# A change to a kernel

A Trainium2 kernel in raw Bass. Each change is traced through the code before it is run; then its result is given, and at the end why.

## The inputs

From the reference program:

~~~python
D_MODEL = 1024
BATCH = 1
SEQ = 512
DEPTH = 2
DEC_BATCH = 8
DEC_SEQ = 1
PAST_LEN = 4096
PAGE_SIZE = 128
N_EVEN = (DEPTH + 1) // 2
N_ODD = DEPTH // 2
D_A = D_MODEL // 2
D_B = D_MODEL // 2
N_HEADS = 8
HEAD_DIM = D_A // N_HEADS
N_KV_HEADS = 2
Q_PER_KV = N_HEADS // N_KV_HEADS
IDX_HEADS = 8
IDX_DIM = 64
TOPK_MAX = 256
Q_BLOCK = 128
N_BUCKETS = 32
REL_MAX_EXACT = N_BUCKETS // 2
REL_MAX_DIST = 128
RG_BLOCKS = 8
RG_BLOCK = D_B // RG_BLOCKS
RG_CONV = 4
RG_C = 8.0
D_C = D_MODEL
CHUNK = 128
C_GROUPS = 8
C_GROUP_DIM = D_C // C_GROUPS
D_FF = 256 * ((8 * D_MODEL // 3 + 255) // 256)
FFN_CONV = 3
EPS = 1e-6
AB_SPLITS = (N_HEADS * HEAD_DIM, N_KV_HEADS * HEAD_DIM, N_KV_HEADS * HEAD_DIM,
             IDX_HEADS * IDX_DIM, IDX_DIM, IDX_HEADS, D_B, D_B)
P_AB = sum(AB_SPLITS)
kernel_name = 'hybrid_dsa_rglru_gmlp_step'
~~~

The reference program's inputs, by name, type and shape:

~~~text
x_prompt: float32 [1, 512, 1024]
x_sample: float32 [8, 1, 1024]
cache_k: float32 [1, 320, 128, 2, 64]
cache_v: float32 [1, 320, 128, 2, 64]
cache_idx_k: float32 [1, 320, 128, 64]
state_rglru_h: float32 [1, 8, 512]
state_rglru_conv: float32 [1, 8, 3, 512]
state_ffn_conv: float32 [2, 8, 2, 2816]
page_table: int32 [8, 32]
norm_mix: float32 [2, 1024]
norm_ffn: float32 [2, 1024]
norm_final: float32 [1024]
rel_bias: float32 [32, 8]
w_in_ab: float32 [1, 1024, 2376]
w_out_ab: float32 [1, 1024, 1024]
rg_conv_w: float32 [1, 4, 512]
rg_conv_b: float32 [1, 512]
rg_wa: float32 [1, 8, 64, 64]
rg_ba: float32 [1, 512]
rg_wx: float32 [1, 8, 64, 64]
rg_bx: float32 [1, 512]
rg_lambda: float32 [1, 512]
w_in_c: float32 [1, 1024, 2048]
b_in_c: float32 [1, 2048]
sgu_norm: float32 [1, 1024]
sgu_w: float32 [1, 8, 128, 128]
sgu_b: float32 [1, 8, 128]
w_out_c: float32 [1, 1024, 1024]
ffn_w_up: float32 [2, 1024, 5632]
ffn_conv_w: float32 [2, 3, 2816]
ffn_conv_b: float32 [2, 2816]
ffn_w_down: float32 [2, 2816, 1024]
~~~

## The kernel

This version passes the check below. Parts that the changes do not touch are left out, as marked.

~~~python
import math
from contextlib import ExitStack
import numpy as np
import concourse.bass as bass
from concourse import mybir
ACT = mybir.ActivationFunctionType
ALU = mybir.AluOpType
AX = mybir.AxisListType
F32 = mybir.dt.float32
F32R = mybir.dt.float32r
BF16 = mybir.dt.bfloat16
I32 = mybir.dt.int32
P = 128
D = 1024
KT_D = D // P
SEQ, DEC = 512, 8
T = SEQ + DEC
HT = T // 2
EPS = 1e-6
D_FF = 2816
NF = D_FF // P
# ... lines 22 to 24 left out
S0, G0 = {}, {}
_s = _g = 0
for _n, _groups, _per in STAGES:
    S0[_n], G0[_n] = _s, _g
# ... lines 29 to 39 left out
GW = 2 + SEQ + 3 * DEC
def vec_columns():
    at, out = 0, {}
# ... lines 43 to 51 left out
        self.eng, self.sem, self.base, self.n = eng, sem, 0, 0
# ... lines 53 to 63 left out
def build_step(nc, ins, outs):
# ... lines 65 to 67 left out
    with ExitStack() as ctx:
        sem = lambda name: ctx.enter_context(nc.semaphore(name))
        base = 16512
        limit = nc.sbuf_usable_end
        def at(name, shape, dt, offset):
            size = int(np.prod(shape[1:])) * (2 if dt == BF16 else 4)
            assert offset % 32 == 0 and offset + size <= limit, (name, offset, size, limit)
            return nc.alloc_sbuf_tensor_at(name, shape, dt, offset=offset)
# ... lines 76 to 80 left out
        o_tmp = o_h + 2 * NF * T * 4
        o_const = o_tmp + 16640
        res = at("res", [P, KT_D, T], F32, o_res)
        xh = at("xh", [P, KT_D, T], F32R, o_xn)
        xl = at("xl", [P, KT_D, T], F32R, o_xn + KT_D * T * 4)
        w_raw = [at(f"w_raw{i}", [P, 8, 256], F32, o_raw + i * SLAB * 4) for i in range(2)]
        w_h = [at(f"w_h{i}", [P, 8, 256], F32R, o_whl + i * SLAB * 4) for i in range(2)]
        w_l = [at(f"w_l{i}", [P, 8, 256], F32R, o_whl + (2 + i) * SLAB * 4) for i in range(2)]
        hh = at("hh", [P, NF, T], F32R, o_h)
# ... lines 90 to 102 stand in the diff
        o_st = o_const + 1024 + (NVEC * 4 + 31) // 32 * 32
        st = at("st", [P, NF, DEC, 2], F32, o_st)
        ost = at("ost", [P, NF, 2 + 2 * DEC], F32, o_st + 1408)
# ... lines 106 to 108 left out
        qt = at("qt", [P, 4, T], F32, o); o += 8320
        o_qi = o
        qit = at("qit", [P, 4, T], F32, o); o += 8320
        relu_b = [at(f"relu{i}", [P, SEQ], F32, o + 2048 * i) for i in range(3)]
        sw = at("sw", [P, NT, 8], F32, o + 6144); o += 8192
        kid = at("kid", [P, T], F32, o); o += 2080
        kt = at("kt", [P, T], F32, o); o += 2080
        vt = at("vt", [P, T], F32, o); o += 2080
        o_wi = o
        wit = at("wit", [8, T], F32, o); o += 2080
# ... lines 119 to 121 left out
        gg = at("gg", [P, 4, T], F32, o); o += 8320
# ... lines 123 to 151 left out
        before = at("before", [P, P], F32, o); o += 512
# ... lines 153 to 188 left out
        vtc = at("vtc", [P, KT_D, T], F32, o); o += 16640
        ut = at("ut", [P, KT_D, T], F32, o); o += 16640
# ... lines 191 to 196 left out
        yt = at("yt", [P, KT_D, T], F32, o_h)
        ps = ctx.enter_context(nc.psum_tensor("ps", [P, 8, 512], F32))
# ... lines 199 to 207 stand in the diff
        d_x, d_c, d_vec, d_tab, d_scr, d_f0, d_sgu = (sem("d_x"), sem("d_c"), sem("d_vec"), sem("d_tab"),
                                                      sem("d_scr"), sem("d_f0"), sem("d_sgu"))
# ... lines 210 to 220 left out
        gelu_b = sem("gelu_b")
# ... lines 222 to 245 left out
        ats_done = sem("ats_done")
        vtr, vev, mix_mm, z_done, wm_done = sem("vtr"), sem("vev"), sem("mix_mm"), sem("z_done"), sem("wm_done")
# ... lines 248 to 254 stand in the diff
        def grp(parity, tile):
            return ps[:, 4 * parity + 2 * tile:4 * parity + 2 * tile + 2, 0:HT]
        def head_of(m):
            return m // 2 + 4 * (m % 2)
        FILL = {"in_ab": 0, "out_ab": 1, "up0": 2, "in_c": 3, "out_c": 4, "up1": 5}
# ... lines 260 to 269 left out
        def _(sp):
            sp.dma_start(res[:], x_t).then_inc(d_x, 16)
            sp.dma_start(vecs[:], vec).then_inc(d_vec, 16)
            sp.dma_start(st[:], ffn0[0]).then_inc(d_st, 16)
            def load(s, slot, n=8):
                sp.dma_start(w_raw[slot][:, 0:n, :],
                             wstream[s, :, 0:n * 256].rearrange("p (k c) -> p k c", c=256)).then_inc(landed[slot], 16)
            for s in range(10):
                if s >= 2:
# ... lines 279 to 286 stand in the diff
            sp.wait_ge(hst_done, 1)
            sp.dma_start(h_o, hst[:]).then_inc(d_out, 16)
            sp.dma_start(c_o, cst[:]).then_inc(d_out, 16)
            sp.wait_ge(pv_mm, DEC - 1)
            for s in (10, 11):
                load(s, s % 2)
            def load_loop(first, n):
                with sp.Fori(0, n // 2) as i:
                    for r in range(2):
                        s = first + r + i * 2
                        sp.wait_ge(w_hi, s - 1)
                        sp.wait_ge(w_lo, s - 1)
# ... lines 299 to 325 left out
        def _(act):
            ch = Chain(act, astep)
            for dst, src, s in ((ident, c_ident, d_c), (relt, rel, d_tab), (dist, c_dist, d_tab),
                                (flip, c_flip, d_tab), (sdist, c_sdist, d_tab), (pt, pages, d_pt),
                                (bits, c_bits, d_pt), (h0s, h0, d_rgs)):
                act.dma_start(dst[:], src).then_inc(s, 16)
            def split(s, slot, n=8):
                act.wait_ge(landed[slot], 16 * (s // 2 + 1) if isinstance(s, int) else s)
                act.activation(w_h[slot][:, 0:n, :], w_raw[slot][:, 0:n, :], ACT.Copy).then_inc(w_hi, 1)
            def squares(n, g, done):
                return act.activation((acc if g == 0 else sq)[:], res[:, 2 * g:2 * g + 2, :], ACT.Square).then_inc(done, 1)
# ... lines 337 to 343 stand in the diff
                act.activation(xh[:, k, :], source, ACT.Copy).then_inc(x_hi, 1)
            act.wait_ge(d_x, 16)
            for g in range(4):
                if g >= 2:
                    act.wait_ge(acc_done, g - 1)
# ... lines 349 to 351 left out
            for k in range(KT_D):
                fill_high(0, k, xn[k % 3][:], xn_done, k + 1)
            def evac_ab(g):
# ... lines 355 to 377 stand in the diff
                ch.link(act.activation(fneg[:, 0:512], ps[0:8, 4, :], ACT.Copy, scale=-1.0))
                ch.link(act.activation(fneg[:, 512:640], ps[0:8, 5, 0:128], ACT.Copy, scale=-1.0))
                act.dma_start(scratch.ap(), fneg[:]).then_inc(d_scr, 16)
                act.wait_ge(sb_mm, 1)
                act.activation(sbias[:].rearrange("p t h -> p (t h)"), ps[:, 6, 0:NT * 8], ACT.Copy,
                               scale=-1.0).then_inc(sb_ev, 1)
                act.wait_ge(d_scr, 16)
                act.dma_start(tabf[:], bass.AP(scratch.ap().tensor, 0, [[1, P], [640, 8], [1, SEQ]])).then_inc(d_scr, 16)
            def table(m):
                act.wait_ge(tab_mm, m + 1)
                act.activation(tab[:, m, :], ps[:, 4 + m % 2, :], ACT.Copy).then_inc(tab_ev, 1)
            def relu(i):
                nk = P * (i // 8 + 2)
# ... lines 391 to 394 left out
            def evac_unit(u):
                act.wait_ge(tr_done, u + 1)
                if u < NUNITS_I:
                    if u >= 4:
                        act.wait_ge(sc_unit, u - 3)
                    dst, src = ikt[u % 4], ps[:, 4 + u % 2, :]
                else:
# ... lines 402 to 404 left out
                    dst, src = kts[v % 8], ps[:, u % 4, :]
# ... lines 406 to 461 left out
            for i in range(32):
                nk = P * (i // 8 + 1)
# ... lines 464 to 466 left out
                act.activation(pr[i % 2][:, 0:nk], lg[i % 2][:, 0:nk], ACT.Exp, scale=-1.0,
                               bias=nmin[:, i % 2:i % 2 + 1],
# ... lines 469 to 481 left out
            act.activation(atr[:, :, 3 * P:4 * P], ps[:, 5, :].rearrange("p (j c) -> p j c", j=4),
                           ACT.Copy).then_inc(at_ev, 1)
# ... lines 484 to 490 left out
            for k in range(4):
                fill_high(1, 4 + k, atr[:, k, :], ats_done, 2)
            def split_next(s, n=8):
# ... lines 494 to 531 stand in the diff
                name = f"down{layer}"
                for q in range(12):
# ... lines 534 to 547 stand in the diff
            down_stage(0, 2)
            act.dma_start(wm[:], sgu_w).then_inc(d_sgu, 16)
# ... lines 550 to 568 stand in the diff
                if g == 5:
                    norm_root(3)
            for k in range(KT_D):
                act.wait_ge(vtr, k + 1)
                act.activation(vnat[:, k, :], ps[:, k % 4, :], ACT.Copy).then_inc(vev, 1)
                if k >= 1:
                    fill_high(4, k - 1, zz[(k - 1) % 2][:], z_done, k)
# ... lines 576 to 594 stand in the diff
                        out = [ps[:, 4 * parity + 2 * t + h, 0:HT] for h in range(2)]
                        hi = [xhi[:, k0 + k, h * HT:(h + 1) * HT] for h in range(2)]
                        lo = [xlo[:, k0 + k, h * HT:(h + 1) * HT] for h in range(2)]
                        for h in range(2):
                            pe.matmul(out[h], wh, hi[h], start=(first and k == 0), stop=False)
                            pe.matmul(out[h], wh, lo[h], start=False, stop=False)
                        for h in range(2):
# ... lines 602 to 609 stand in the diff
                for h in range(2):
                    for t in range(2):
                        ins = pe.matmul(stat_ps(n)[:, h, :], ones[:], acc[:, t, h * HT:(h + 1) * HT],
                                        start=(t == 0), stop=(t == 1))
                ins.then_inc(stat_mm, 1)
            pe.wait_ge(setup_v, 2)
            stats(0, (acc_done, 3))
            def bias_products():
                pe.wait_ge(d_tab, 64)
                pe.wait_ge(d_c, 16)
                pe.wait_ge(rms_done, 1)
# ... lines 621 to 636 left out
            def index_product(i):
# ... lines 638 to 645 stand in the diff
                    pe.wait_ge(relu_done, i - 3)
                pe.matmul(ps[:, 4 + i % 4, 0:P * (blk + 1)], qit[rows_, h // 2, blk * P:(blk + 1) * P],
                          kid[rows_, 0:P * (blk + 1)], start=True, stop=True).then_inc(idx_mm, 1)
# ... lines 649 to 704 left out
            for g in range(10):
                slot = g % 2
# ... lines 707 to 713 stand in the diff
                        wh = w_h[slot][:, k, t * P:(t + 1) * P]
                        wl = w_l[slot][:, k, t * P:(t + 1) * P]
# ... lines 716 to 719 left out
                        for h in range(2):
                            ins = pe.matmul(ps[:, 2 * t + h, 0:HT], wl, xh[:, k, h * HT:(h + 1) * HT], start=False,
                                            stop=(k == 7))
# ... lines 723 to 730 stand in the diff
            for n in range(8):
# ... lines 732 to 841 left out
            pe.wait_ge(pv_ev, DEC)
# ... lines 843 to 864 stand in the diff
                        q = r % 3
                        if q == 0:
# ... lines 867 to 887 stand in the diff
                    pe.wait_ge(vnorm, k + 1)
# ... lines 889 to 893 left out
                if k >= 1:
# ... lines 895 to 898 left out
                    for n in range(NCH):
                        ins = pe.matmul(ps[:, 4 + j % 4, n * P:(n + 1) * P], vnat[:, j, n * P:(n + 1) * P], wm[:, j, :],
# ... lines 901 to 909 stand in the diff
            tt, ts, stt = dve.tensor_tensor, dve.tensor_scalar, dve.scalar_tensor_tensor
            def split(s, slot, n=8):
# ... lines 912 to 914 left out
            def add_squares(n, g, ready, value):
                dve.wait_ge(ready, value)
                if g >= 2:
                    dve.wait_ge(acc_done, 3 * n + g - 1)
# ... lines 919 to 925 stand in the diff
                for k in range(KT_D):
                    if k >= 3:
                        dve.wait_ge(x_lo, 8 * fill + k - 2)
                    stt(xn[k % 3][:], res[:, k, :], col(gains[0], gains[1] + k), rstd[:], ALU.mult, ALU.mult)\
                        .then_inc(xn_done, 1)
# ... lines 931 to 938 left out
            ts(rows[:], pt[:], 4.0, col("row_mod4", 0), ALU.mult, ALU.add).then_inc(rows_done, 1)
            def evac_ab(g):
# ... lines 941 to 961 stand in the diff
                    if q % 16 == 0:
# ... lines 963 to 966 left out
                    if q % 16 == 15:
                        ts(pick[blk][:], pick[blk][:], -3.2e38, BIG, ALU.is_ge, ALU.mult).then_inc(topk_done, 1)
            def accumulate(i):
# ... lines 970 to 973 left out
                if h == 0:
                    ts(pick[blk][:], r, w, None, ALU.mult).then_inc(score_acc, 1)
                else:
                    dve.wait_ge(score_acc, i)
                    stt(pick[blk][:], r, w, pick[blk][:], ALU.mult, ALU.add).then_inc(score_acc, 1)
            def sample_operands():
# ... lines 980 to 985 left out
                tt(mrow[0:8, :].rearrange("p (b h) -> p b h", h=8),
# ... lines 987 to 994 stand in the diff
                ins.then_inc(q_ready, 1)
            def decay_constants():
                L = [lamt[:, n, :] for n in range(8)]
                lam = vecs[:, VC["rg_lam"]:VC["rg_lam"] + 4]
                stt(L[0], lam, -1.0, lam, ALU.mult, ALU.max).then_inc(sp_z, 1)
                dve.wait_ge(sp_e, 1)
                ts(L[2], L[1], 1.0, None, ALU.add).then_inc(sp_z, 1)
# ... lines 1002 to 1009 left out
                ch.link(ts(L[5], lam, -1.0, 0.0, ALU.mult, ALU.max))
                ch.link(tt(L[4], L[4], L[5], ALU.add))
# ... lines 1012 to 1019 stand in the diff
                    for tap in range(4):
                        w = col("rg_w", 4 * tap + j)
                        for part in range(2):
                            dst = xc[:, j, 0:SEQ] if part == 0 else xc[:, j, SEQ:T]
# ... lines 1024 to 1041 left out
            for g in range(10):
# ... lines 1043 to 1063 left out
                for half in range(2):
# ... lines 1065 to 1067 left out
                    for b in range(DEC):
                        if sample_scored(b) == 2 * g + half:
                            last = score(b)
                evac_ab(g)
                if g >= 4:
                    topk_rounds(q, rounds[g][2])
# ... lines 1074 to 1080 stand in the diff
            def logits_in(b):
                dve.wait_ge(sl_mm, b + 1)
                tt(sl[:, b, :, :], ps[:, 4 + b % 2, 0:NT * 8].rearrange("p (t h) -> p t h", h=8), sbias[:],
                   ALU.add).then_inc(sl_done, 1)
# ... lines 1085 to 1087 left out
            def rg_share(j):
# ... lines 1089 to 1091 left out
                stt(th[:, j, :], th[:, j, :], 2.0, q1[:, j, :], ALU.mult, ALU.mult).then_inc(e_done, 1)
# ... lines 1093 to 1131 left out
            def p_logits(i):
                nk = P * (i // 8 + 1)
# ... lines 1134 to 1139 left out
            def p_turned(i):
                nk = P * (i // 8 + 1)
# ... lines 1142 to 1208 left out
            def add_group(name, g):
                dve.wait_ge(slab_done, S0[name] + (g + 1) * (3 if name[:4] == "down" else 1))
                for t in range(2):
# ... lines 1212 to 1229 stand in the diff
                with dve.Fori(0, NF // 2) as i:
                    ch.enter(i, 4)
                    for r in range(2):
# ... lines 1233 to 1239 stand in the diff
                        n = GW - 2
                        ch.link(ts(t1[:], gbuf[r][:, 0:n], w[0], bias, ALU.mult, ALU.add))
# ... lines 1242 to 1284 stand in the diff
                    dve.wait_ge(x_lo, 32 + k - 1)
                ts(z[:, SEQ:T], vtc[:, k, SEQ:T], sw0[:, k:k + 1], sb0[:, k:k + 1], ALU.mult, ALU.add)
                dve.wait_ge(mix_mm, k + 1)
                ch.link(tt(z[:, 0:SEQ].rearrange("p (n t) -> p n t", n=NCH),
# ... lines 1289 to 1299 stand in the diff
        def _(pool):
            def fill_low(fill, k, source, ready, value):
                pool.wait_ge(x_hi, 8 * fill + k + 1)
                pool.tensor_tensor(xl[:, k, :], source, xh[:, k, :].bitcast(F32), ALU.subtract).then_inc(x_lo, 1)
# ... lines 1304 to 1330 left out
            pool.memset(wax[:], 0.0).then_inc(wax0, 1)
# ... lines 1332 to 1339 stand in the diff
            for j in range(4):
# ... lines 1341 to 1344 left out
            pool.wait_ge(slab_done, 10)
# ... lines 1346 to 1376 left out
            for i in range(32):
# ... lines 1378 to 1380 left out
                pool.tensor_tensor(bm[i % 2][:, 0:P * (blk + 1)], tab[:, m, SEQ - P - P * blk:SEQ], pick[blk][:],
                                   ALU.add).then_inc(bm_done, 1)
# ... lines 1383 to 1385 left out
                    gather(vg, cache_v, b, s_v)
# ... lines 1387 to 1395 stand in the diff
                    pool.wait_ge(d_f0, 16)
                for r in range(2):
                    pool.memset(gbuf[r][:, 0:2], 0.0).then_inc(gbuf_free, 1)
                with pool.Fori(0, NF // 2) as i:
                    for r in range(2):
                        g = G0[f"up{layer}"] + r + i * 2
                        f = layer * NF + r + i * 2
                        trip = gbuf[r][:, 2 + SEQ:].rearrange("p (b c) -> p b c", c=3)
# ... lines 1404 to 1410 stand in the diff
                        pool.tensor_copy(ost[:, bass.ds(r + i * 2, 1), 2:].rearrange("p a (b c) -> p (a b) c", c=2),
# ... lines 1412 to 1418 stand in the diff
            for k in range(KT_D):
# ... lines 1420 to 1426 stand in the diff
    def bucket(n):
# ... lines 1428 to 1436 left out
    before = np.triu(np.ones((P, P), np.float32), 1)
# ... lines 1438 to 1440 left out
def kernel(**a):
# ... lines 1442 to 1444 left out
    def tiles(w):
# ... lines 1446 to 1460 left out
    def up(w):
# ... lines 1462 to 1467 left out
    ident, flip, before, dist, sdist, bits, mod4 = shape_constants()
# ... lines 1469 to 1492 left out
    arrays, ins, outs = {}, [], []
# ... lines 1494 to 1511 left out
~~~

## The check

Each version is built for the chip and then run in the instruction-level simulator with its race detector on. The run must end, and the outputs must be finite and agree with the reference within bounds. A version can fail by a data race, a semaphore race, a deadlock, NaN or inf, wrong values, a read of memory that it has not written, or a refusal by the build. The simulator fills memory that was never written with NaN and refuses most reads of bytes that still belong to an earlier tile. The race detector takes semaphore waits and drains, with what follows from them, as order. Queue order serves between TensorE's matmuls and transposes, except in the row-tile case below; on another engine it does not order a compute instruction's write after an earlier compute instruction's read, whatever the distance. It also counts as data races, when nothing orders them, two engines on one PSUM bank and 32-partition quadrant, reads included; two matmuls from different row tiles of one tiling mode into one bank and quadrant; and two Pool instructions in which different Q7 cores both read or both write the same 16 partitions, the cores being counted from each operand's start partition. A wait on an engine's compute instruction covers its earlier compute instructions. Most reads of SBUF or PSUM bytes last written under another tensor's name are refused, padding included.

## Change 1, to the kernel above

~~~diff
--- before.py
+++ after.py
@@ -90,13 +90,12 @@
         hl = at("hl", [P, NF, T], F32R, o_h + NF * T * 4)
         sq = at("sq", [P, 2, T], F32, o_tmp)
         acc = at("acc", [P, 2, T], F32, o_tmp + 4160)
-        rstd = at("rstd", [P, T], F32, o_tmp + 8320)
-        xn = [at(f"xn{i}", [P, T], F32, o_tmp + 10400 + 2080 * i) for i in range(3)]
+        xn = [at(f"xn{i}", [P, T], F32, o_tmp + 8320 + 2080 * i) for i in range(3)]
+        rstd = at("rstd", [P, T], F32, o_tmp + 14560)
         gbuf = [at(f"gbuf{i}", [P, GW], F32, o_tmp + 2176 * i) for i in range(2)]
         t1 = at("t1", [P, GW - 2], F32, o_tmp + 4352)
         t2 = at("t2", [P, GW - 2], F32, o_tmp + 6528)
-        gel = at("gel", [P, GW - 2], F32, o_tmp + 8704)
-        hf = [at(f"hf{i}", [P, T], F32, o_tmp + 10880 + 2080 * i) for i in range(2)]
+        hf = [at(f"hf{i}", [P, T], F32, o_tmp + 8704 + 2080 * i) for i in range(2)]
         ident = at("ident", [P, P], F32, o_const)
         ones = at("ones", [P, P], F32, o_const + 512)
         vecs = at("vecs", [P, NVEC], F32, o_const + 1024)
@@ -199,9 +198,10 @@
         scratch = nc.dram_tensor("bias_by_distance", (8, 640), F32)
         landed = [sem(f"slab_landed{i}") for i in range(2)]
         w_hi, w_lo, slab_done = sem("w_hi"), sem("w_lo"), sem("slab_done")
-        act_free, dve_free = sem("act_free"), sem("dve_free")
+        a_free, b_free = sem("a_free"), sem("b_free")
         xn_done, x_hi, x_lo = sem("xn_done"), sem("x_hi"), sem("x_lo")
         h_hi, h_lo = sem("h_hi"), sem("h_lo")
+        h_ready = sem("h_ready")
         conv_done, gel_done, st_in, gbuf_free = sem("conv_done"), sem("gel_done"), sem("st_in"), sem("gbuf_free")
         sq_done, acc_done, stat_mm, rms_done, rstd_done = (sem("sq_done"), sem("acc_done"), sem("stat_mm"),
                                                            sem("rms_done"), sem("rstd_done"))
@@ -248,7 +248,10 @@
         vnorm = sem("vnorm")
         y_done = sem("y_done")
         def stat_ps(n):
-            return ps[:, 6:8, 0:HT] if n == 0 else ps[:, 0:2, 0:HT]
+            b = {0: 6, 3: 0, 5: 0}.get(n, 4)
+            return ps[:, b:b + 2, 0:HT]
+        def norm_tile(n):
+            return xn[0] if n == 3 else rstd
         block = ctx.enter_context(nc.Block())
         col = lambda name, n: vecs[:, VC[name] + n:VC[name] + n + 1]
         halves = lambda a: a.rearrange("p (h c) -> p h c", h=2)
@@ -279,8 +282,8 @@
                     sp.wait_ge(w_hi, s - 1)
                     sp.wait_ge(w_lo, s - 1)
                 load(s, s % 2)
-            sp.wait_ge(act_free, 4)
-            sp.wait_ge(dve_free, 4)
+            sp.wait_ge(a_free, 4)
+            sp.wait_ge(b_free, 4)
             sp.dma_start(k_o, kt[:]).then_inc(d_out, 16)
             sp.dma_start(v_o, vt[:]).then_inc(d_out, 16)
             sp.dma_start(ki_o, kid[0:64, :]).then_inc(d_out, 16)
@@ -337,7 +340,7 @@
             def norm_root(n):
                 act.wait_ge(stat_mm, n + 1)
                 act.wait_ge(setup_v, 2)
-                return act.activation(halves(rstd[:]), stat_ps(n), ACT.Sqrt, scale=1.0 / D,
+                return act.activation(halves(norm_tile(n)[:]), stat_ps(n), ACT.Sqrt, scale=1.0 / D,
                                       bias=epsc[:]).then_inc(rms_done, 1)
             def fill_high(fill, k, source, ready, value):
                 act.wait_ge(ready, value)
@@ -355,23 +358,23 @@
                 act.wait_ge(half_done, g + 1)
                 a = grp(0, 0)
                 if g == 0:
-                    act.activation(halves(kid[:]), a, ACT.Copy).then_inc(act_free, 1)
+                    act.activation(halves(kid[:]), a, ACT.Copy).then_inc(a_free, 1)
                 elif g in (1, 2):
-                    act.activation(halves(qit[:, 2 * g - 2, :]), a, ACT.Copy).then_inc(act_free, 1)
+                    act.activation(halves(qit[:, 2 * g - 2, :]), a, ACT.Copy).then_inc(a_free, 1)
                 elif g == 3:
-                    act.activation(halves(vt[:]), a, ACT.Copy).then_inc(act_free, 1)
+                    act.activation(halves(vt[:]), a, ACT.Copy).then_inc(a_free, 1)
                 elif g in (4, 5):
-                    act.activation(halves(qt[:, 2 * g - 8, :]), a, ACT.Copy, scale=-0.125).then_inc(act_free, 1)
+                    act.activation(halves(qt[:, 2 * g - 8, :]), a, ACT.Copy, scale=-0.125).then_inc(a_free, 1)
                 elif g in (6, 7):
                     j = 2 * g - 12
                     act.activation(xr[:, j, 3:3 + HT], a[:, 0, :], ACT.Copy)
                     act.activation(xr[:, j, 3 + HT:3 + SEQ], a[:, 1, 0:SEQ - HT], ACT.Copy)
                     act.activation(xr[:, j, 3 + SEQ:].rearrange("p (b c) -> p b c", c=4)[:, :, 3],
-                                   a[:, 1, SEQ - HT:HT], ACT.Copy).then_inc(act_free, 1)
+                                   a[:, 1, SEQ - HT:HT], ACT.Copy).then_inc(a_free, 1)
                 else:
-                    act.activation(halves(gg[:, 2 * g - 16, :]), a, ACT.Gelu_apprx_tanh).then_inc(act_free, 1)
+                    act.activation(halves(gg[:, 2 * g - 16, :]), a, ACT.Gelu_apprx_tanh).then_inc(a_free, 1)
             def gelu_of(g):
-                act.wait_ge(dve_free, g + 1)
+                act.wait_ge(b_free, g + 1)
                 act.activation(gg[:, 2 * g - 15, :], gg[:, 2 * g - 15, :], ACT.Gelu_apprx_tanh).then_inc(gelu_b, 1)
             def bias_tables():
                 act.wait_ge(f_mm, 1)
@@ -494,38 +497,36 @@
                 if s + 2 < NSLABS:
                     act.wait_ge(slab_done, s + 1)
                     split(s + 2, s % 2, n)
-            def out_stage(name, norm):
-                for g in range(4):
-                    if g < 3:
-                        split_next(S0[name] + g)
-                    act.wait_ge(dve_free, G0[name] + g + 1)
-                    if g >= 2:
-                        act.wait_ge(acc_done, 3 * norm + g - 1)
-                    squares(norm, g, act_free)
+            def fill_scaled(norm, fill, tiles):
+                for k in tiles:
+                    fill_high(fill, k, xn[k % 3][:], xn_done, 8 * (norm if norm < 3 else norm - 1) + k + 1)
+            def group_squares(name, norm, g):
+                act.wait_ge(b_free, G0[name] + g + 1)
+                if g >= 2:
+                    act.wait_ge(acc_done, 3 * norm + g - 1)
+                squares(norm, g, a_free)
+            def out_stage(name, norm, fill):
+                for g in range(3):
+                    split_next(S0[name] + g)
+                    group_squares(name, norm, g)
+                act.wait_ge(slab_done, S0[name] + 4)
+                fill_scaled(norm, fill, (0, 1))
+                group_squares(name, norm, 3)
+                fill_scaled(norm, fill, range(2, KT_D))
                 split_next(S0[name] + 3)
-            def norm_fill(norm, fill):
                 norm_root(norm)
-                for k in range(KT_D):
-                    fill_high(fill, k, xn[k % 3][:], xn_done, 8 * (norm if norm < 3 else norm - 1) + k + 1)
             def up_stage(layer):
                 name = f"up{layer}"
                 with act.Fori(0, NF // 2) as i:
                     for r in range(2):
                         s = S0[name] + r + i * 2
-                        g = G0[name] + r + i * 2
                         f = layer * NF + r + i * 2
                         act.wait_ge(slab_done, s + 1)
-                        act.wait_ge(gbuf_free, f + 1 + 2 * layer)
-                        a = grp(r, 0)
-                        act.activation(gbuf[r][:, 2:2 + HT], a[:, 0, :], ACT.Copy)
-                        act.activation(gbuf[r][:, 2 + HT:2 + SEQ], a[:, 1, 0:SEQ - HT], ACT.Copy)
-                        act.activation(gbuf[r][:, 2 + SEQ:].rearrange("p (b c) -> p b c", c=3)[:, :, 2],
-                                       a[:, 1, SEQ - HT:HT], ACT.Copy).then_inc(act_free, 1)
                         act.wait_ge(landed[r], 16 * ((S0[name] + 2) // 2 + 1) + i * 16)
                         act.activation(w_h[r][:], w_raw[r][:], ACT.Copy).then_inc(w_hi, 1)
                         act.wait_ge(conv_done, f + 1)
-                        act.activation(gel[:], t1[:], ACT.Gelu_apprx_tanh).then_inc(gel_done, 1)
-                        act.wait_ge(dve_free, g + 1)
+                        act.activation(t1[:], t1[:], ACT.Gelu_apprx_tanh).then_inc(gel_done, 1)
+                        act.wait_ge(h_ready, f + 1)
                         act.activation(hh[:, bass.ds(i * 2 + r, 1), :].rearrange("p a t -> p (a t)"), hf[r][:],
                                        ACT.Copy).then_inc(h_hi, 1)
             def down_stage(layer, norm):
@@ -534,14 +535,12 @@
                     if q < 11:
                         split_next(S0[name] + q, 6 if q % 3 == 0 else 8)
                     if q % 3 == 2:
-                        g = q // 3
-                        act.wait_ge(dve_free, G0[name] + g + 1)
-                        if g >= 2:
-                            act.wait_ge(acc_done, 3 * norm + g - 1)
-                        squares(norm, g, act_free)
+                        group_squares(name, norm, q // 3)
+                        if layer == 0:
+                            fill_scaled(norm, FILL["in_c"], (2 * (q // 3), 2 * (q // 3) + 1))
                 split_next(S0[name] + 11)
-            out_stage("out_ab", 1)
-            norm_fill(1, 2)
+                norm_root(norm)
+            out_stage("out_ab", 1, FILL["up0"])
             act.wait_ge(d_out, 16 * 5)
             act.wait_ge(at_tr, 4)
             up_stage(0)
@@ -550,19 +549,20 @@
             act.dma_start(sb_b[:], sgu_b).then_inc(d_sgu, 16)
             act.dma_start(sw0[:], sgu_w0).then_inc(d_sgu, 16)
             act.dma_start(sb0[:], sgu_b0).then_inc(d_sgu, 16)
-            norm_fill(2, 3)
             for g in range(8):
-                act.wait_ge(slab_done, S0["in_c"] + g + 1)
+                if g < 7:
+                    split_next(S0["in_c"] + g)
                 dst, j = (vtc, 2 * g) if g < 4 else (ut, 2 * g - 8)
                 bcol = (8 + j) if g < 4 else j
-                act.activation(halves(dst[:, j, :]), grp(g % 2, 0), ACT.Gelu_apprx_tanh,
-                               bias=col("b_in", bcol)).then_inc(act_free, 1)
-                split_next(S0["in_c"] + g)
-                act.wait_ge(dve_free, G0["in_c"] + g + 1)
-                act.activation(dst[:, j + 1, :], dst[:, j + 1, :], ACT.Gelu_apprx_tanh).then_inc(gelu_b, 1)
+                act.wait_ge(a_free, G0["in_c"] + g + 1)
+                act.activation(dst[:, j, :], dst[:, j, :], ACT.Gelu_apprx_tanh, bias=col("b_in", bcol)).then_inc(gelu_b, 1)
+                act.wait_ge(b_free, G0["in_c"] + g + 1)
+                act.activation(dst[:, j + 1, :], dst[:, j + 1, :], ACT.Gelu_apprx_tanh,
+                               bias=col("b_in", bcol + 1)).then_inc(gelu_b, 1)
+                if g == 7:
+                    split_next(S0["in_c"] + g)
                 if g < 4:
-                    act.wait_ge(gelu_b, 2 + g + 1)
-                    act.wait_ge(act_free, G0["in_c"] + g + 1)
+                    act.wait_ge(gelu_b, 2 + 2 * g + 2)
                     if g >= 2:
                         act.wait_ge(acc_done, 3 * 3 + g - 1)
                     act.activation((acc if g == 0 else sq)[:], vtc[:, 2 * g:2 * g + 2, :], ACT.Square).then_inc(sq_done, 1)
@@ -576,19 +576,19 @@
             fill_high(4, 7, zz[1][:], z_done, 8)
             act.wait_ge(vnorm, 8)
             act.dma_start(cv_o, vtc[:, :, SEQ:T]).then_inc(d_out, 16)
-            out_stage("out_c", 4)
-            norm_fill(4, 5)
+            out_stage("out_c", 4, FILL["up1"])
             act.wait_ge(d_out, 16 * 6)
             up_stage(1)
             down_stage(1, 5)
-            norm_root(5)
         @block.tensor
         def _(pe):
-            def use_slab(slot, parity, s, first, last, xhi, xlo, k0=0, nk=8, x_wait=None):
+            def use_slab(slot, parity, s, first, last, xhi, xlo, k0=0, nk=8, x_wait=None, middle=None):
                 pe.wait_ge(w_lo, s + 1)
                 for k in range(nk):
                     if x_wait is not None:
                         pe.wait_ge(x_wait[0], x_wait[1] + k0 + k + 1)
+                    if middle is not None and k == 4:
+                        middle()
                     for t in range(2):
                         wh = w_h[slot][:, k, t * P:(t + 1) * P]
                         wl = w_l[slot][:, k, t * P:(t + 1) * P]
@@ -602,8 +602,8 @@
                             ins = pe.matmul(out[h], wl, hi[h], start=False, stop=(last and k == nk - 1))
                 ins.then_inc(slab_done, 1)
             def free(g):
-                pe.wait_ge(act_free, g - 1)
-                pe.wait_ge(dve_free, g - 1)
+                pe.wait_ge(a_free, g - 1)
+                pe.wait_ge(b_free, g - 1)
             def stats(n, *waits):
                 for s_, v_ in waits:
                     pe.wait_ge(s_, v_)
@@ -638,8 +638,8 @@
                 blk, h = i // 8 + 1, i % 8
                 rows_ = slice(64 * (h % 2), 64 * (h % 2) + 64)
                 if i == 0:
-                    pe.wait_ge(act_free, 3)
-                    pe.wait_ge(dve_free, 3)
+                    pe.wait_ge(a_free, 3)
+                    pe.wait_ge(b_free, 3)
                 if i == 3:
                     pe.wait_ge(wi_nat, 1)
                 if i >= 4:
@@ -707,7 +707,7 @@
                 pe.wait_ge(w_lo, g + 1)
                 for t in range(2):
                     if g >= 1:
-                        pe.wait_ge(act_free if t == 0 else dve_free, g)
+                        pe.wait_ge(a_free if t == 0 else b_free, g)
                     for k in range(8):
                         if g == 0:
                             pe.wait_ge(x_lo, k + 1)
@@ -723,8 +723,8 @@
                         if k == 7:
                             ins.then_inc(half_done if t == 0 else slab_done, 1)
                         beside(g, 8 * t + k)
-            pe.wait_ge(act_free, 10)
-            pe.wait_ge(dve_free, 10)
+            pe.wait_ge(a_free, 10)
+            pe.wait_ge(b_free, 10)
             pe.wait_ge(d_wax, 64)
             pe.wait_ge(sc_free, 8)
             pe.wait_ge(ev_a, NUNITS_I)
@@ -843,22 +843,28 @@
             for b in range(DEC):
                 ins = pe.transpose(ps[:, 7, 2 * P + 8 * b:2 * P + 8 * b + 8], pvs[:, b, :], ident[0:8, 0:8])
             ins.then_inc(pv_tr, 1)
-            def out_stage(name, fill, norm):
+            def first_slabs(name, norm):
+                g = G0[name]
+                free(g)
+                use_slab(0, 0, S0[name], True, True, xh, xl, x_wait=(x_lo, 8 * FILL[name]),
+                         middle=lambda: stats(norm, (acc_done, 3 * norm + 3), (a_free, g), (b_free, g)))
+                free(g + 1)
+                pe.wait_ge(rms_done, norm + 1)
+                use_slab(1, 1, S0[name] + 1, True, True, xh, xl)
+            def out_stage(name):
                 with pe.Fori(0, 2) as i:
-                    for r in range(2):
-                        g = G0[name] + r + i * 2
-                        free(g)
-                        use_slab(r, r, S0[name] + r + i * 2, True, True, xh, xl,
-                                 x_wait=(x_lo, 8 * fill) if r == 0 else None)
-                stats(norm, (acc_done, 3 * norm + 3))
-            def up_stage(layer):
-                name = f"up{layer}"
-                with pe.Fori(0, NF // 2) as i:
                     for r in range(2):
                         free(G0[name] + r + i * 2)
                         use_slab(r, r, S0[name] + r + i * 2, True, True, xh, xl,
                                  x_wait=(x_lo, 8 * FILL[name]) if r == 0 else None)
-            def down_stage(layer, norm):
+            def up_stage(layer, norm):
+                name = f"up{layer}"
+                first_slabs(name, norm)
+                with pe.Fori(0, NF // 2 - 1) as i:
+                    for r in range(2):
+                        free(G0[name] + 2 + r + i * 2)
+                        use_slab(r, r, S0[name] + 2 + r + i * 2, True, True, xh, xl)
+            def down_stage(layer):
                 name = f"down{layer}"
                 with pe.Fori(0, 2) as i:
                     for r in range(6):
@@ -867,21 +873,20 @@
                             free(G0[name] + r // 3 + i * 2)
                         use_slab(r % 2, r // 3, S0[name] + r + i * 6, q == 0, q == 2, hh, hl,
                                  k0=8 * q, nk=6 if q == 2 else 8, x_wait=(h_lo, NF * layer) if r < 3 else None)
-                stats(norm, (acc_done, 3 * norm + 3))
-            out_stage("out_ab", 1, 1)
-            up_stage(0)
-            down_stage(0, 2)
-            for first in (0, 4, 6):
+            out_stage("out_ab")
+            up_stage(0, 1)
+            down_stage(0)
+            first_slabs("in_c", 2)
+            for first in (2, 6):
                 if first == 6:
-                    stats(3, (acc_done, 12), (act_free, G0["in_c"] + 5), (dve_free, G0["in_c"] + 5))
+                    stats(3, (acc_done, 12), (gelu_b, 10), (a_free, G0["in_c"] + 5), (b_free, G0["in_c"] + 5))
                     pe.wait_ge(rms_done, 4)
-                with pe.Fori(0, 2 if first == 0 else 1) as i:
+                with pe.Fori(0, 2 if first == 2 else 1) as i:
                     for r in range(2):
                         free(G0["in_c"] + first + r + i * 2)
-                        use_slab(r, r, S0["in_c"] + first + r + i * 2, True, True, xh, xl,
-                                 x_wait=(x_lo, 8 * FILL["in_c"]) if first == 0 and r == 0 else None)
-            pe.wait_ge(act_free, G0["out_c"])
-            pe.wait_ge(dve_free, G0["out_c"])
+                        use_slab(r, r, S0["in_c"] + first + r + i * 2, True, True, xh, xl)
+            pe.wait_ge(a_free, G0["out_c"])
+            pe.wait_ge(b_free, G0["out_c"])
             pe.wait_ge(wm_done, 1)
             for k in range(KT_D + 1):
                 if k < KT_D:
@@ -901,9 +906,10 @@
                                         start=True, stop=True)
                     ins.then_inc(mix_mm, 1)
             pe.wait_ge(z_done, 8)
-            out_stage("out_c", 4, 4)
-            up_stage(1)
-            down_stage(1, 5)
+            out_stage("out_c")
+            up_stage(1, 4)
+            down_stage(1)
+            stats(5, (acc_done, 18))
         @block.vector
         def _(dve):
             ch = Chain(dve, vstep)
@@ -919,7 +925,7 @@
                 tt(acc[:], acc[:], sq[:], ALU.add).then_inc(acc_done, 1)
             def norm_scale(n):
                 dve.wait_ge(rms_done, n + 1)
-                dve.reciprocal(rstd[:], rstd[:]).then_inc(rstd_done, 1)
+                dve.reciprocal(norm_tile(n)[:], norm_tile(n)[:]).then_inc(rstd_done, 1)
                 dve.wait_ge(rstd_done, n + 1)
             def norm_fill(n, fill, gains, count):
                 norm_scale(n)
@@ -941,21 +947,21 @@
                 dve.wait_ge(slab_done, g + 1)
                 b = grp(0, 1)
                 if g == 0:
-                    ts(halves(wit[:]), b[0:8], DEC ** -0.5 * 0.125, None, ALU.mult).then_inc(dve_free, 1)
+                    ts(halves(wit[:]), b[0:8], DEC ** -0.5 * 0.125, None, ALU.mult).then_inc(b_free, 1)
                 elif g in (1, 2):
-                    dve.tensor_copy(halves(qit[:, 2 * g - 1, :]), b).then_inc(dve_free, 1)
+                    dve.tensor_copy(halves(qit[:, 2 * g - 1, :]), b).then_inc(b_free, 1)
                 elif g == 3:
-                    dve.tensor_copy(halves(kt[:]), b).then_inc(dve_free, 1)
+                    dve.tensor_copy(halves(kt[:]), b).then_inc(b_free, 1)
                 elif g in (4, 5):
-                    ts(halves(qt[:, 2 * g - 7, :]), b, -0.125, None, ALU.mult).then_inc(dve_free, 1)
+                    ts(halves(qt[:, 2 * g - 7, :]), b, -0.125, None, ALU.mult).then_inc(b_free, 1)
                 elif g in (6, 7):
                     j = 2 * g - 11
                     dve.tensor_copy(xr[:, j, 3:3 + HT], b[:, 0, :])
                     dve.tensor_copy(xr[:, j, 3 + HT:3 + SEQ], b[:, 1, 0:SEQ - HT])
                     dve.tensor_copy(xr[:, j, 3 + SEQ:].rearrange("p (b c) -> p b c", c=4)[:, :, 3],
-                                    b[:, 1, SEQ - HT:HT]).then_inc(dve_free, 1)
+                                    b[:, 1, SEQ - HT:HT]).then_inc(b_free, 1)
                 else:
-                    dve.tensor_copy(halves(gg[:, 2 * g - 15, :]), b).then_inc(dve_free, 1)
+                    dve.tensor_copy(halves(gg[:, 2 * g - 15, :]), b).then_inc(b_free, 1)
             def topk_rounds(first, n):
                 for q in range(first, first + n):
                     blk = q // 16 + 1
@@ -987,8 +993,8 @@
                    ident[0:8, 0:8].rearrange("p (a h) -> p a h", a=1).broadcast_to((8, DEC, 8)),
                    wit[0:8, SEQ:T].rearrange("p (b a) -> p b a", a=1).broadcast_to((8, DEC, 8)), ALU.mult).then_inc(wib_rhs, 1)
             def attention_queries():
-                dve.wait_ge(act_free, 6)
-                dve.wait_ge(dve_free, 6)
+                dve.wait_ge(a_free, 6)
+                dve.wait_ge(b_free, 6)
                 for h in range(2):
                     ins = dve.tensor_copy(qbd[64 * h:64 * h + 64, :, 4 * h:4 * h + 4],
                                           qt[64 * h:64 * h + 64, :, SEQ:T].rearrange("p j b -> p b j"))
@@ -1012,8 +1018,8 @@
                 ts(L[6], L[4], 8.0, None, ALU.mult)
                 ts(L[7], L[4], -8.0, None, ALU.mult).then_inc(sp_c, 1)
             def convolution():
-                dve.wait_ge(act_free, 8)
-                dve.wait_ge(dve_free, 8)
+                dve.wait_ge(a_free, 8)
+                dve.wait_ge(b_free, 8)
                 dve.wait_ge(xr_st, 1)
                 quads = xr[:, :, 3 + SEQ:].rearrange("p j (b c) -> p j b c", c=4)
                 for j in range(4):
@@ -1074,7 +1080,7 @@
                     q += rounds[g][2]
             last.then_inc(sc_all, 1)
             dve.wait_ge(sc_all, 2)
-            dve.wait_ge(act_free, 10)
+            dve.wait_ge(a_free, 10)
             dve.memset(onesb[:], 1.0)
             ch.link(dve.memset(cand[:], 0))
             bc = lambda a: a.rearrange("p (b a) -> p b a", a=1).broadcast_to((P, DEC, NT))
@@ -1212,18 +1218,32 @@
                     for h in range(2):
                         r = res[:, 2 * g + t, h * HT:(h + 1) * HT]
                         ins = tt(r, ps[:, 4 * (g % 2) + 2 * t + h, 0:HT], r, ALU.add)
-                ins.then_inc(dve_free, 1)
+                ins.then_inc(b_free, 1)
             def split_next(s, n=8):
                 if s + 2 < NSLABS:
                     split(s + 2, s % 2, n)
-            def out_stage(name, norm):
+            def scaled(norm, fill, gains, tiles):
+                for k in tiles:
+                    if k >= 3:
+                        dve.wait_ge(x_lo, 8 * fill + k - 2)
+                    ts(xn[k % 3][:], res[:, k, :], col(gains[0], gains[1] + k), None, ALU.mult).then_inc(xn_done, 1)
+            def out_stage(name, norm, fill, gains):
                 for g in range(4):
                     add_group(name, g)
                     if g < 3:
                         split_next(S0[name] + g)
+                    if g == 1:
+                        dve.wait_ge(b_free, G0[name] + 2)
+                        dve.wait_ge(x_lo, 8 * fill)
+                        scaled(norm, fill, gains, (0, 1, 2))
+                    if g == 3:
+                        dve.wait_ge(b_free, G0[name] + 4)
+                        scaled(norm, fill, gains, (3,))
                     if g >= 1:
-                        add_squares(norm, g, act_free, G0[name] + g + 1)
+                        add_squares(norm, g, a_free, G0[name] + g + 1)
+                scaled(norm, fill, gains, range(4, KT_D))
                 split_next(S0[name] + 3)
+                norm_scale(norm)
             def up_stage(layer):
                 name = f"up{layer}"
                 dve.wait_ge(d_st, 16 * (layer + 1))
@@ -1233,7 +1253,15 @@
                         s = S0[name] + r + i * 2
                         g = G0[name] + r + i * 2
                         f = layer * NF + r + i * 2
-                        dve.wait_ge(act_free, g + 1)
+                        dve.wait_ge(slab_done, s + 1)
+                        dve.wait_ge(gbuf_free, f + 2 + 2 * layer)
+                        a, u = grp(r, 0), grp(r, 1)
+                        tt(gbuf[r][:, 2:2 + HT], a[:, 0, :], rstd[:, 0:HT], ALU.mult)
+                        tt(gbuf[r][:, 2 + HT:2 + SEQ], a[:, 1, 0:SEQ - HT], rstd[:, HT:SEQ], ALU.mult)
+                        tt(gbuf[r][:, 2 + SEQ:].rearrange("p (b c) -> p b c", c=3)[:, :, 2],
+                           a[:, 1, SEQ - HT:HT], rstd[:, SEQ:T], ALU.mult).then_inc(a_free, 1)
+                        tt(halves(hf[r][:]), u, halves(rstd[:]), ALU.mult).then_inc(b_free, 1)
+                        dve.wait_ge(a_free, g + 1)
                         dve.wait_ge(st_in, f + 1)
                         w = [vecs[:, bass.ds(VC["ffn_w"] + (3 * layer + tap) * NF + r + i * 2, 1)] for tap in range(3)]
                         bias = vecs[:, bass.ds(VC["ffn_b"] + layer * NF + r + i * 2, 1)]
@@ -1242,43 +1270,45 @@
                         ch.link(stt(t2[:], gbuf[r][:, 1:n + 1], w[1], t1[:], ALU.mult, ALU.add))
                         stt(t1[:], gbuf[r][:, 2:n + 2], w[2], t2[:], ALU.mult, ALU.add).then_inc(conv_done, 1)
                         split(s + 2, r)
+                        dve.wait_ge(b_free, g + 1)
                         dve.wait_ge(gel_done, f + 1)
-                        u = grp(r, 1)
-                        tt(hf[r][:, 0:HT], u[:, 0, :], gel[:, 0:HT], ALU.mult)
-                        tt(hf[r][:, HT:SEQ], u[:, 1, 0:SEQ - HT], gel[:, HT:SEQ], ALU.mult)
-                        tt(hf[r][:, SEQ:T], u[:, 1, SEQ - HT:HT], gel[:, SEQ + 2:n:3], ALU.mult).then_inc(dve_free, 1)
+                        tt(hf[r][:, 0:SEQ], hf[r][:, 0:SEQ], t1[:, 0:SEQ], ALU.mult)
+                        tt(hf[r][:, SEQ:T], hf[r][:, SEQ:T], t1[:, SEQ + 2:n:3], ALU.mult).then_inc(h_ready, 1)
                     ch.leave(NF // 2)
             def down_stage(layer, norm):
                 name = f"down{layer}"
                 for q in range(12):
+                    g = q // 3
                     if q % 3 == 2:
-                        add_group(name, q // 3)
+                        add_group(name, g)
                     if q < 11:
                         split_next(S0[name] + q, 6 if q % 3 == 0 else 8)
-                    if q % 3 == 2 and q > 2:
-                        add_squares(norm, q // 3, act_free, G0[name] + q // 3 + 1)
+                    if q % 3 == 2 and layer == 0:
+                        dve.wait_ge(b_free, G0[name] + g + 1)
+                        scaled(norm, FILL["in_c"], ("norm_mix", 8), (2 * g, 2 * g + 1))
+                    if q % 3 == 2 and g >= 1:
+                        add_squares(norm, g, a_free, G0[name] + g + 1)
                 split_next(S0[name] + 11)
-            out_stage("out_ab", 1)
-            norm_fill(1, 2, ("norm_ffn", 0), 1)
+                norm_scale(norm)
+            out_stage("out_ab", 1, FILL["up0"], ("norm_ffn", 0))
             up_stage(0)
             down_stage(0, 2)
-            norm_fill(2, 3, ("norm_mix", 8), 2)
             for g in range(8):
                 dve.wait_ge(slab_done, S0["in_c"] + g + 1)
-                dst, j = (vtc, 2 * g + 1) if g < 4 else (ut, 2 * g - 7)
-                ts(halves(dst[:, j, :]), grp(g % 2, 1), col("b_in", (8 if g < 4 else 0) + j), None, ALU.add)\
-                    .then_inc(dve_free, 1)
+                dst, j = (vtc, 2 * g) if g < 4 else (ut, 2 * g - 8)
+                tt(halves(dst[:, j, :]), grp(g % 2, 0), halves(rstd[:]), ALU.mult).then_inc(a_free, 1)
+                tt(halves(dst[:, j + 1, :]), grp(g % 2, 1), halves(rstd[:]), ALU.mult).then_inc(b_free, 1)
                 split_next(S0["in_c"] + g)
                 if 1 <= g < 4:
                     add_squares(3, g, sq_done, 4 + g + 1)
                 if g == 5:
                     norm_scale(3)
-                    dve.wait_ge(gelu_b, 2 + 4)
+                    dve.wait_ge(gelu_b, 2 + 8)
                     for k in range(KT_D):
-                        stt(vtc[:, k, :], vtc[:, k, :], col("sgu_norm", k), rstd[:], ALU.mult, ALU.mult).then_inc(vnorm, 1)
+                        stt(vtc[:, k, :], vtc[:, k, :], col("sgu_norm", k), norm_tile(3)[:], ALU.mult, ALU.mult).then_inc(vnorm, 1)
             dve.wait_ge(vnorm, 8)
             dve.wait_ge(d_sgu, 64)
-            dve.wait_ge(gelu_b, 2 + 8)
+            dve.wait_ge(gelu_b, 2 + 16)
             for k in range(KT_D):
                 z = zz[k % 2]
                 if k >= 2:
@@ -1289,11 +1319,9 @@
                            ps[:, 4 + k % 4, :].rearrange("p (n t) -> p n t", n=NCH),
                            sb_b[:, k:k + 1, :].broadcast_to((P, NCH, P)), ALU.add))
                 tt(z[:], z[:], ut[:, k, :], ALU.mult).then_inc(z_done, 1)
-            out_stage("out_c", 4)
-            norm_fill(4, 5, ("norm_ffn", 8), 3)
+            out_stage("out_c", 4, FILL["up1"], ("norm_ffn", 8))
             up_stage(1)
             down_stage(1, 5)
-            norm_scale(5)
             for k in range(KT_D):
                 stt(yt[:, k, :], res[:, k, :], col("norm_final", k), rstd[:], ALU.mult, ALU.mult).then_inc(y_done, 1)
         @block.gpsimd
@@ -1332,8 +1360,8 @@
             for b in range(2, 7):
                 pool.wait_ge(tr_done, 4 * (b - 1))
                 gather(ik, cache_i, b, s_ik)
-            pool.wait_ge(act_free, 8)
-            pool.wait_ge(dve_free, 8)
+            pool.wait_ge(a_free, 8)
+            pool.wait_ge(b_free, 8)
             pool.wait_ge(d_rgc, 64)
             pool.tensor_copy(cst[:, :, 0:3], xr[:, :, SEQ:SEQ + 3])
             quads = xr[:, :, 3 + SEQ:].rearrange("p j (b c) -> p j b c", c=4)
@@ -1387,9 +1415,10 @@
             pool.wait_ge(rg_done, 4)
             for k in range(8):
                 fill_low(1, k, gg[:, k, :] if k < 4 else atr[:, k - 4, :], None, 0)
-            def up_stage(layer, fill):
+            def up_stage(layer, fill, norm):
                 for k in range(KT_D):
                     fill_low(fill, k, xn[k % 3][:], None, 0)
+                pool.wait_ge(stat_mm, norm + 1)
                 pool.wait_ge(d_st, 16 * (layer + 1))
                 pool.wait_ge(d_out, 16 * 5)
                 if layer == 1:
@@ -1404,7 +1433,7 @@
                         one = lambda t, w: t[:, bass.ds(r + i * 2, 1), :].rearrange("p a c -> p (a c)")
                         pool.tensor_copy(trip[:, :, 0:2], st[:, bass.ds(r + i * 2, 1), :, :].rearrange("p a b c -> p (a b) c"))\
                             .then_inc(st_in, 1)
-                        pool.wait_ge(act_free, g + 1)
+                        pool.wait_ge(a_free, g + 1)
                         pool.wait_ge(st_in, f + 1)
                         pool.tensor_copy(ost[:, bass.ds(r + i * 2, 1), 0:2].rearrange("p a c -> p (a c)"),
                                          gbuf[r][:, SEQ:SEQ + 2])
@@ -1412,7 +1441,7 @@
                                          trip[:, :, 1:3]).then_inc(gbuf_free, 1)
                         pool.wait_ge(h_hi, f + 1)
                         pool.tensor_tensor(one(hl, T), hf[r][:], one(hh, T).bitcast(F32), ALU.subtract).then_inc(h_lo, 1)
-            up_stage(0, 2)
+            up_stage(0, FILL["up0"], 1)
             pool.wait_ge(d_sgu, 64)
             pool.affine_select(out=wm[:], in_=wm[:], compare_op=ALU.is_ge, fill=0.0, base=0,
                                pattern=[[0, KT_D], [1, P]], channel_multiplier=-1).then_inc(wm_done, 1)
@@ -1420,7 +1449,7 @@
                 fill_low(3, k, xn[k % 3][:], None, 0)
             for k in range(KT_D):
                 fill_low(4, k, zz[k % 2][:], None, 0)
-            up_stage(1, 5)
+            up_stage(1, FILL["up1"], 4)
 _OUT = [("y", (P, KT_D, T)), ("k", (P, T)), ("v", (P, T)), ("ki", (64, T)), ("h", (P, 4, 1 + DEC)),
         ("c", (P, 4, 27)), ("cv", (P, KT_D, DEC)), ("f", (2, P, NF, 2 + 2 * DEC))]
 def shape_constants():
~~~

### Trace

1. The diff, in order.
   - SBUF: xn0..2 move to o_tmp+8320/10400/12480, rstd to o_tmp+14560, hf0/1 to o_tmp+8704/10784; gel goes.
   - Semaphores: act_free and dve_free become a_free and b_free; h_ready is new.
   - stat_ps: norms 1, 2, 4 use banks 4-5; norm_tile(3) is xn[0].
   - ScalarE: out_stage and down_stage absorb the high fills and norm_root; up_stage loses its gbuf copies and applies Gelu in t1; in_c applies Gelu to both tiles in SBUF.
   - TensorE: first_slabs puts stats into the middle of the first slab (k == 4); loops are re-cut.
   - VectorE: `scaled` writes xn without rstd; rstd multiplies PSUM results in up_stage and in_c; gelu_b thresholds rise.
   - Pool: up_stage waits stat_mm; fill indices are named.

2. Space. rstd ends at 14560+2080 = 16640, exactly where o_const begins. hf1 ends at 12864, below rstd. t2 is 6528..8672, ending below hf0. rstd therefore shares no bytes with gbuf, t1, t2 or hf, as it must, being live through up_stage.

3. Do banks 4-5 collide in first_slabs? Slab 0 has parity 0, banks 0-3. `stats(norm, (acc_done, 3 * norm + 3), (a_free, g), (b_free, g))` waits for group g-1, the parity-1 group, to be evacuated. Slab 1 (banks 4-7) follows `pe.wait_ge(rms_done, norm + 1)`, which is the ScalarE read of the statistics. Slab 0's open accumulation lies in other banks, so the start flag of the statistics, which by the Trainium skill's PSUM page clears bits per bank and quadrant, does not touch it. Closed.

4. up_stage, gbuf_free. Two memsets give 2. f = 0 waits 2; f = 1 waits 3, trip 0's Pool copy; f = 2 waits 4, trip 1's Pool copy, which follows Pool's `hf[0]` subtraction of trip 0, and that one waited h_hi for the ScalarE read. So rewriting hf[0] is ordered. Last trip of layer 0, f = 21: 23, trip 20's increment. Layer 1, f = 22: 22+2+2 = 26 = 24+2 memsets. The counts hold. In t1, the next `ts(t1...)` follows `dve.wait_ge(a_free, g + 1)`, whose increment comes from a VectorE instruction later than the preceding readers of t1. Closed.

5. Are t1, gbuf and st_in copies early against acc? gbuf1 reaches into acc. Pool waits `stat_mm, norm + 1` before memsets and copies; VectorE waits `slab_done, s + 1`, and stats sits inside that first slab. Both close.

6. out_stage for out_ab (norm 1, fill 2). Could xh be overwritten while slab 3 still reads it? ScalarE waits `slab_done, S0[name] + 4` before tiles 0, 1. VectorE at g = 1 writes xn0..2 after x_lo 16, which ends fills 0 and 1. At g = 3, tile 3 waits x_lo 8*2+3-2 = 17, the Pool low fill of tile 0. ScalarE reaches that fill after squares 0..2; squares(2) wants acc_done 4, from VectorE's add at g = 1. Pool stands in up_stage(0) at `fill_low(fill, k, ...)` with nothing before it but the fill 1 loop. VectorE then adds squares 3 after ScalarE's tiles 0, 1. The chain moves, and tiles 4..7 follow one at a time.

7. down_stage(0), norm 2, fill FILL["in_c"] = 3. This fill now starts inside the stage. On ScalarE at q = 2: group_squares(0), then fill_scaled tiles 0 and 1. At q = 5: group_squares(1), then tiles 2 and 3. Tile 3 waits xn_done 8*2+3+1 = 20.
   On VectorE at q = 2: tiles 0 and 1 are written without an x_lo wait, xn_done 18. At q = 5: tile 2 gives 19; tile 3 meets `dve.wait_ge(x_lo, 8 * fill + k - 2)` with 24+3-2 = 25. It reuses xn[0], which Pool must first have read for tile 0.

8. Who gives x_lo 25? Pool's `fill_low(3, k, xn[k % 3][:], None, 0)` with k = 0. After `up_stage(0, FILL["up0"], 1)` the Pool stream has, before that loop, `pool.wait_ge(d_sgu, 64)` and the affine_select on wm. So is d_sgu at 64 by then?

9. Who gives d_sgu? The printed issuers are ScalarE's: `act.dma_start(wm[:], sgu_w).then_inc(d_sgu, 16)`, then sb_b, sw0, sb0, four times 16 = 64, precisely the threshold both Pool and VectorE use. They stand after `down_stage(0, 2)` in ScalarE's stream. No hunk moves them. Before the change, norm_fill(2, 3) came after these DMAs, so Pool's fill never held up anything ahead of them.

10. The cycle, by value. ScalarE at q = 5 of down_stage(0) waits xn_done 20. xn_done stands at 19 since VectorE waits x_lo 25. x_lo stands at 24 (fills 0, 1, 2) since Pool waits d_sgu 64. d_sgu stands at 0 since ScalarE has not left down_stage. Could Pool pass on its own? It reaches the wait after h_lo 22, and no other printed increment of d_sgu exists. Each engine's stream is in order, so none of the three goes past its wait.
    Even without tile 3, `norm_root(norm)` at the end of ScalarE's down_stage waits stat_mm 3, which TensorE gives in first_slabs("in_c", 2) only after x_lo 28 or more; this is the same Pool dependence, still ahead of the four DMAs.

11. The rest, briefly. In in_c, norm_tile(3) = xn[0] is written after stat_mm 4, which follows TensorE's x_lo waits for fill 3, so its Pool readers are done. gelu_b counts 2 per group: 2+8 after four groups, 2+16 after eight, matching the waits. down_stage(1) skips scaled and Pool has no further wait there. In out_c the fill 5 wait is x_lo 40, met by fill 4's zz tiles.

12. Weighing. Buffers, banks and counters close up to group 1 of down0. There the three-engine ring of step 10 stands on every schedule: ScalarE waits VectorE, VectorE waits Pool, Pool waits DMAs that ScalarE issues later. All accesses before it are ordered on the lines traced, so the forecast is a hang.

Verdict before the run: it deadlocks (chance of passing: 3 in 100).

### Result

The version deadlocked.

~~~text
DeadlockException: Deadlock detected!
simulate(): machine quiescent with 27 timeline(s) still parked — deadlock:
  core 0 I-1198: parked on SemWait { wait: SyncWait { sync_type: semaphore, id: 107, ant_name: Some("xn_done"), wait_mode: sem_ge_imm, wait_value: Some(20), wait_reg: None }, receive_overhead_ns: 8 }
  core 0 I-298: parked on SemWait { wait: SyncWait { sync_type: semaphore, id: 102, ant_name: Some("w_hi"), wait_mode: sem_ge_reg, wait_value: None, wait_reg: Some("SP_tmp_290") }, receive_overhead_ns: 0 }
  core 0 I-5306: parked on SemWait { wait: SyncWait { sync_type: semaphore, id: 103, ant_name: Some("w_lo"), wait_mode: sem_ge_reg, wait_value: None, wait_reg: Some("PE_tmp_5303") }, receive_overhead_ns: 12 }
  core 0 I-8993: parked on SemWait { wait: SyncWait { sync_type: semaphore, id: 109, ant_name: Some("x_lo"), wait_mode: sem_ge_imm, wait_value: Some(25), wait_reg: None }, receive_overhead_ns: 7 }
[cut]
~~~

## Trying a fix

Step 10 found this ring: xn_done parked at 20 is its ScalarE wait, x_lo at 25 its VectorE wait. Pool's d_sgu wait is past the cut. Pool must supply fill 3 before waiting; moving ScalarE's DMAs earlier instead could overwrite bytes that down0 likely still reads.

~~~diff
--- before.py
+++ after.py
@@ -1443,9 +1443,9 @@
                         pool.tensor_tensor(one(hl, T), hf[r][:], one(hh, T).bitcast(F32), ALU.subtract).then_inc(h_lo, 1)
             up_stage(0, FILL["up0"], 1)
+            for k in range(KT_D):
+                fill_low(3, k, xn[k % 3][:], None, 0)
             pool.wait_ge(d_sgu, 64)
             pool.affine_select(out=wm[:], in_=wm[:], compare_op=ALU.is_ge, fill=0.0, base=0,
                                pattern=[[0, KT_D], [1, P]], channel_multiplier=-1).then_inc(wm_done, 1)
-            for k in range(KT_D):
-                fill_low(3, k, xn[k % 3][:], None, 0)
             for k in range(KT_D):
                 fill_low(4, k, zz[k % 2][:], None, 0)
~~~

Pool now raises x_lo from 24 to 32 on x_hi alone, so VectorE and ScalarE finish down0, TensorE reaches the statistics, and ScalarE issues the four DMAs. Pool then masks wm well before TensorE's wm_done wait, and fill 4 still comes after it. No count or address changes. The remaining risk is a second fault in in_c, out_c or layer 1, which the hang hid, or in left-out lines. Chance of passing: 77 in 100.

The patched version passed the check.

The pass confirms that the ring was the only fault this check meets; the patched version was not run on a chip. The patch cures it: Pool supplies fill 3 before it waits for the DMAs, and no wait is dropped. It gives up only the masking of `wm` ahead of fill 3. The order that the try gives for the end of down0 is not exact: the statistics come first, because ScalarE's `norm_root` waits for stat_mm 3 and VectorE's `norm_scale` for rms_done 3 before either engine leaves down0. Another place would be ScalarE's four DMAs; that moving them could overwrite bytes in use was a guess at left-out lines.

## Why change 1 failed

The deciding rule is in the code: each engine's stream stops at its unmet wait, so a wait never ends if its release depends, directly or through other engines, on a later instruction of the same stream. Before the change, ScalarE issued the DMAs ahead of `norm_fill(2, 3)`, which protected Pool's order. A chip would hang too: the Trainium skill's page on hangs lists unsatisfiable waits as a cause (not run).

The trace in hindsight. The cause reached is the real one, and steps 7 to 10 decided it. The result settles the doubt in step 10 whether Pool could get past its wait alone: VectorE stayed parked. The pass of the patched version agrees with the closings of steps 2 to 6 and 11 as far as the check sees them. No second fault showed.

To carry over. When work is moved earlier on one engine, list what that engine issues after the new place, and check whether another engine waits for any of it before it supplies what the moved work waits for, even on lines the diff leaves alone.
